# A change to a kernel

A Trainium2 kernel in raw Bass. Each change is traced through the code before it is run; then its result is given, and at the end why.

## The inputs

From the reference program:

~~~python
D_MODEL = 1024
BATCH = 1
SEQ = 512
DEPTH = 2
CHUNK = 64
Q_BLOCK = 128
N_BUCKETS = 32
MAX_DISTANCE = 128
EPS = 1e-6
A_HEADS = D_MODEL // 256
A_QK_DIM = 64
A_V_DIM = 2 * A_QK_DIM
A_WIDTH = A_HEADS * A_V_DIM
CONV_CH = D_MODEL // 2
CONV_WIDTH = 31
EVEN_IN = 3 * A_WIDTH + 2 * CONV_CH
GLA_HEADS = 4
GLA_KEY = D_MODEL // 2
GLA_VAL = D_MODEL
GLA_DK = GLA_KEY // GLA_HEADS
GLA_DV = GLA_VAL // GLA_HEADS
GATE_RANK = 16
GATE_TAU = 16.0
ODD_IN = 2 * GLA_KEY + 2 * GLA_VAL + GATE_RANK
PEER_HEADS = 8
N_KEYS = 128
N_EXPERTS = N_KEYS * N_KEYS
PEER_TOPK = 16
PEER_KEY_DIM = 256
PEER_HALF = PEER_KEY_DIM // 2
TOKEN_BLOCK = 128
kernel_name = "hybrid_diffattn_conformer_gla_peer"
_drawn_inputs = setup_inputs
def setup_inputs(seed: int = 0) -> dict:
    key = jax.random.key(seed)
    ks = iter(jax.random.split(key, 32))
    f32 = jnp.float32
    n_even = (DEPTH + 1) // 2
    n_odd = DEPTH // 2
    def nrm(shape, scale):
        return jax.random.normal(next(ks), shape, f32) * scale
    def gain(shape):
        return 1.0 + nrm(shape, 0.02)
    return {
        "x": nrm((BATCH, SEQ, D_MODEL), 1.0),
        "rel_bias": nrm((N_BUCKETS, A_HEADS), 0.1),
        "ln_mix": gain((DEPTH, D_MODEL)),
        "ln_ffn": gain((DEPTH, D_MODEL)),
        "even_w_in": nrm((n_even, D_MODEL, EVEN_IN), D_MODEL ** -0.5),
        "lam_q1": nrm((n_even, A_QK_DIM), 0.1),
        "lam_k1": nrm((n_even, A_QK_DIM), 0.1),
        "lam_q2": nrm((n_even, A_QK_DIM), 0.1),
        "lam_k2": nrm((n_even, A_QK_DIM), 0.1),
        "subln_g": gain((n_even, A_V_DIM)),
        "conv_w": nrm((n_even, CONV_WIDTH, CONV_CH), CONV_WIDTH ** -0.5),
        "conv_b": nrm((n_even, CONV_CH), 0.02),
        "conv_ln_g": gain((n_even, CONV_CH)),
        "conv_ln_b": nrm((n_even, CONV_CH), 0.02),
        "even_w_out": nrm((n_even, A_WIDTH + CONV_CH, D_MODEL), (A_WIDTH + CONV_CH) ** -0.5),
        "odd_w_in": nrm((n_odd, D_MODEL, ODD_IN), D_MODEL ** -0.5),
        "w_gate2": nrm((n_odd, GATE_RANK, GLA_KEY), GATE_RANK ** -0.5),
        "b_gate2": nrm((n_odd, GLA_KEY), 0.1),
        "gla_norm_g": gain((n_odd, GLA_DV)),
        "odd_w_out": nrm((n_odd, GLA_VAL, D_MODEL), GLA_VAL ** -0.5),
        "peer_w_query": nrm((DEPTH, D_MODEL, PEER_HEADS * PEER_KEY_DIM), D_MODEL ** -0.5),
        "peer_sub_keys": nrm((DEPTH, PEER_HEADS, 2, N_KEYS, PEER_HALF), PEER_HALF ** -0.5),
        "peer_u": nrm((DEPTH, N_EXPERTS, D_MODEL), D_MODEL ** -0.5),
        "peer_v": nrm((DEPTH, N_EXPERTS, D_MODEL), 0.25),
        "ln_final": gain((D_MODEL,)),
    }
def setup_inputs(seed=0):
    import zlib
    import numpy as np
    out = dict(_drawn_inputs(seed))
    spreads = {}
    factors = {'lam_q1': 63.302,
     'conv_ln_g': 2.825,
     'conv_ln_b': 3.035,
     'gla_norm_g': 14.551,
     'ln_final': 8.117,
     'ln_ffn': 3.034,
     'subln_g': 2.951}
    for name, (base, spread) in spreads.items():
        noise = np.random.default_rng([zlib.crc32(name.encode()), seed]).standard_normal(out[name].shape)
        drawn = base * np.exp(spread * noise) if base else spread * noise
        out[name] = __import__('jax').numpy.asarray(drawn.astype(out[name].dtype))
    for name, factor in factors.items():
        out[name] = (out[name] * factor).astype(out[name].dtype)
    return out
~~~

## The kernel

This version passes the check below. Parts that the changes do not touch are left out, as marked.

~~~python
import math
from contextlib import ExitStack
import numpy as np
import concourse.bass as bass
from concourse import mybir
F32 = mybir.dt.float32
BF16 = mybir.dt.bfloat16
U32 = mybir.dt.uint32
ALU = mybir.AluOpType
ACT = mybir.ActivationFunctionType
AX = mybir.AxisListType.X
P = 128
D = 1024
T = 512
KD = D // P
TT = T // P
# ... lines 17 to 19 left out
QK = 64
# ... lines 21 to 24 left out
CHUNK = 64
# ... lines 26 to 28 left out
TAU = 16.0
PH = 8
TOPK = 16
NK = 128
REL = 640
TPG = 4
NG = NK // TPG
STREAM = 2 * NK
RING = 8
CHK = 32
GT = 1
TD = T - GT * P
DT = TT - GT
NCK = TD // CHK
# ... lines 43 to 51 stand in the diff
C_CONVW = C_SUBG + 1
C_CONVB = C_CONVW + CT * TAPS
C_LNG = C_CONVB + CT
C_LNB = C_LNG + CT
C_GLAG = C_LNB + CT
C_LAM = C_GLAG + 2
NCOL = C_LAM + 4
K_ID = 0
# ... lines 60 to 67 left out
A_XS = 16384
A_PICK = 20480
A_X = A_PICK + 3 * TT * P
A_GR = A_X + 4096 + 3072 + 256
A_SMALL = A_GR + 2 * TPG * TD
A_RING = A_SMALL + 2176
# ... lines 74 to 80 stand in the diff
    skew_d = nc.dram_tensor("skew_scratch", [HEADS, P, REL], F32).ap()
    with ExitStack() as ctx:
        def sb(name, shape, dt=F32):
            return ctx.enter_context(nc.sbuf_tensor(name, shape, dt))
        def sem(name):
            return ctx.enter_context(nc.semaphore(name))
        x = sb("x_res", [P, TT, D])
        xnT = sb("xnT", [P, KD, T])
        xnh = sb("xnh", [P, KD, TD], BF16)
        xnl = sb("xnl", [P, KD, TD], BF16)
# ... lines 91 to 113 left out
        ps = ctx.enter_context(nc.psum_tensor("ps", [P, 8, 512], F32))
        def view(at, *shape):
            n = int(np.prod(shape))
            v = arena[:, at:at + n]
            if len(shape) == 1:
                return v
            names = "abcd"[:len(shape)]
            return v.rearrange(f"p ({' '.join(names)}) -> p {' '.join(names)}", **dict(zip(names[1:], shape[1:])))
        def viewb(at, *shape):
            n = int(np.prod(shape)) // 2
            v = arena[:, at:at + n].bitcast(BF16)
            names = "abcd"[:len(shape)]
            return v.rearrange(f"p ({' '.join(names)}) -> p {' '.join(names)}", **dict(zip(names[1:], shape[1:])))
        ident = const[:, K_ID:K_ID + P]
# ... lines 128 to 132 left out
        hi = viewb(A_HI, RING, D)
        lo = viewb(A_LO, RING, D)
        xs = view(A_XS, TT, D)
        xg = xs[:, 0]
        hst = [view(A_XS + D + TPG * TD * s, TPG, TD) for s in range(2)]
        hsf = [view(A_XS + D + TPG * TD * s, TPG * TD) for s in range(2)]
        picks = view(A_PICK, 3, TT, P)
        pk = viewb(A_GR + TPG * TD, 4, TD)
# ... lines 141 to 173 left out
        qk_w = view(A_X, KD * 2 * P + 2 * NK)
# ... lines 175 to 178 left out
        sc = view(o + 1024, TT, 2, NK)
        sc2 = view(o + 2048, TT, 2, NK)
# ... lines 181 to 192 left out
        ex = view(o + 512, TT * PH, TOPK)
        esm = view(o + 1024, TT * PH)
        erc = view(o + 1056, TT * PH)
        gt = view(o + 1088, TT, P)
        pos = [view(o + 1600 + 64 * s, TT * TOPK) for s in range(3)]
        eidx = view(o + 1792, P).bitcast(U32)
        hg = view(o + 1920, P)
        cf = view(o + 2048, P)
        assert o + 2176 <= A_RING
# ... lines 202 to 209 stand in the diff
        f_g = view(0, D)
        f_y = view(4096, TT, D)
        consts_in = sem("consts_in")
        x_in = [sem(f"x_in{tt}") for tt in range(TT)]
        lnf_in = sem("lnf_in")
# ... lines 215 to 267 left out
        tile_used = sem("tile_used")
        gelu_done = sem("gelu_done")
        h_out = [sem(f"h_out{s}") for s in range(2)]
# ... lines 271 to 275 left out
        topk_done = sem("topk_done")
        ge_sub = sem("ge_sub")
        ge_exp = sem("ge_exp")
        ge_ready = sem("ge_ready")
        pick_tr = sem("pick_tr")
        pick_i = sem("pick_i")
        oh_ready = sem("oh_ready")
        g_built = sem("g_built")
        g_read = sem("g_read")
        g_out = [sem(f"g_out{s}") for s in range(2)]
        gh_in = [sem(f"gh_in{s}") for s in range(2)]
        cf_ready = sem("cf_ready")
        chi_ready = sem("chi_ready")
        clo_ready = sem("clo_ready")
# ... lines 290 to 305 left out
        def _(sp):
# ... lines 307 to 320 left out
            def peer_loads(L):
                T0, G0 = STREAM * L, 2 * NG * L
# ... lines 323 to 326 left out
                def head_load(h):
                    sp.wait_ge(s_done, h + (PH * L + 1))
                    sp.dma_start(qk_w, wq_d[L, h]).then_inc(wq_in, 16)
                def stream_load(src, g, s):
                    sp.wait_ge(hi_ready, T0 + TPG * (g - 1))
                    sp.wait_ge(lo_ready, T0 + TPG * (g - 1))
                    sp.dma_start(rawf[s], src).then_inc(raw_in[s], 16)
                with sp.Fori(0, PH) as h:
                    head_load(h)
                    for s in range(2):
                        stream_load(u_d[L, h * 2 + (2 + s)], h * 2 + (2 + s), s)
                with sp.Fori(PH, 2 * PH - 1) as h:
# ... lines 339 to 361 stand in the diff
            sp.dma_start(skew_d.rearrange("h p r -> p h r"), m_tab).then_inc(tab_out, 16)
            sp.wait_ge(tab_out, 16)
            skewed = bass.AP(skew_d.tensor, P - 1, [[REL - 1, P], [P * REL, HEADS], [1, T]])
            sp.dma_start(m_bias, skewed).then_inc(bias_in, 16)
            for b in range(2, NB0):
# ... lines 367 to 372 left out
            sp.wait_ge(tile_used, STREAM + RING)
# ... lines 374 to 386 left out
        def _(pool):
            pool.memset(m_up[:, :, 0:TAPS - 1], 0.0).then_inc(pool_prep, 1)
            def gather(L, g):
# ... lines 390 to 392 left out
                if g < P and g % TOPK == 0:
                    pool.wait_ge(eidx_ready, PH * L + g // TOPK + 1)
                at = bass.IndirectOffsetOnAxis(ap=eidx[:, g % P:g % P + 1], axis=0)
                pool.indirect_dma_start(ring[n % NBUF], None, ur_d[L] if g < P else vr_d[L], at).then_inc(gat_in[n % NBUF], 16)
            for g in range(2 * P):
                gather(0, g)
            pool.wait_ge(tile_used, STREAM + RING)
# ... lines 400 to 404 left out
        def _(act):
            act.sem_inc(g_read, 2)
            act.sem_inc(gelu_done, 2)
            for s in range(2):
                act.dma_start(prime[s:s + 1], const_d[s:s + 1, 0:P]).then_inc(h_out[s], 16)
                act.dma_start(prime[2 + s:3 + s], const_d[s:s + 1, 0:P]).then_inc(g_out[s], 16)
            for s in range(2):
                act.wait_ge(h_out[s], 16)
                act.wait_ge(g_out[s], 16)
            def norm(k):
# ... lines 415 to 421 left out
                act.activation(std[:], ss[:], ACT.Sqrt, bias=epsc[:], scale=1.0 / D).then_inc(norm_std, 1)
            def norm_out(k):
                for kd in range(KD):
                    act.wait_ge(xt_done, KD * k + kd + 1)
                    act.activation(xnT[:, kd], ps[:, kd % 2], ACT.Copy,
                                   scale=cols[:, C_GAIN + KD * k + kd:C_GAIN + KD * k + kd + 1]).then_inc(xt_out, 1)
            unit = [0]
            def unit_out(dst, func=ACT.Copy, scale=1.0, rows=P):
# ... lines 430 to 432 left out
                act.activation(dst, ps[0:rows, j % 2], func, scale=scale).then_inc(p_free, 1)
            def mixer0():
# ... lines 435 to 437 left out
                act.activation(lame[:], ps[:, 7, 0:2], ACT.Exp).then_inc(setup_ev, 1)
# ... lines 439 to 454 left out
                def evac(u):
# ... lines 456 to 459 left out
                    act.activation(m_pT[:, u % 2, 0:n], ps[:, 6, 0:n], ACT.Copy).then_inc(pt_out, 1)
# ... lines 461 to 463 left out
                    act.activation(m_ao[:, u // HEADS, (u % HEADS) * DV:(u % HEADS + 1) * DV],
                                   ps[:, 7, (u % 2) * DV:(u % 2 + 1) * DV], ACT.Copy)
# ... lines 466 to 470 left out
                for u in range(16):
# ... lines 472 to 476 left out
                    if u == 8:
                        act.wait_ge(st_done, 2)
                        act.activation(m_std, ps[:, 1], ACT.Sqrt, bias=epsc[:], scale=1.0 / (CT * P)).then_inc(cstd_ready, 1)
                    if u == 11:
                        for ct in range(CT):
                            act.wait_ge(cn_ready, ct + 1)
                            act.activation(m_cat[:, CT + ct], m_y[:, ct], ACT.Silu, bias=cols[:, C_LNB + ct:C_LNB + ct + 1],
                                           scale=cols[:, C_LNG + ct:C_LNG + ct + 1]).then_inc(conv_out, 1)
                act.drain()
                act.activation(hstd[:], hss[:], ACT.Sqrt, bias=epsc[:], scale=1.0 / DV).then_inc(hstd_ready, 1)
            def mixer1():
# ... lines 488 to 490 left out
                for tt in range(TT):
# ... lines 492 to 494 left out
                    act.activation(g_rl[:, tt], ps[:, j % 2], ACT.Relu, scale=-1.0)
                    act.activation(g_ab[:, tt], ps[:, j % 2], ACT.Abs).then_inc(p_free, 1)
                act.drain()
                act.activation(g_ab, g_ab, ACT.Exp, scale=-1.0)
                act.drain()
                act.activation(g_ab, g_ab, ACT.Ln, bias=1.0).then_inc(lg_abs, 1)
                for h in range(HEADS):
                    unit_out(g_qT[:, h], scale=float(P) ** -0.5)
                for tt in range(TT):
                    unit_out(g_dec[:, tt], ACT.Exp, scale=-1.0 / TAU)
# ... lines 505 to 507 left out
                act.activation(dcy[:].rearrange("p h c -> p (h c)"), ps[:, j % 2, 0:HEADS * NCH], ACT.Exp,
                               scale=-1.0 / TAU).then_inc(p_free, 1)
# ... lines 510 to 523 left out
                act.activation(hstd[:], hss[:], ACT.Sqrt, bias=epsc[:], scale=1.0 / DVG).then_inc(hstd_ready, 1)
            def split_hi(n, s, first):
                if first is not None:
                    act.wait_ge(raw_in[s // TPG], first)
                act.wait_ge(tile_used, n + 1)
                act.activation(hi[:, s], raw[s // TPG][:, s % TPG], ACT.Copy).then_inc(hi_ready, 1)
            def peer(L):
                T0, G0 = STREAM * L, 2 * NG * L
                norm(2 * L + 1)
                norm_out(2 * L + 1)
                def ahead(n):
                    split_hi(T0 + n, n % RING, 8 * G0 + 16 * (n // RING + 1) if n % TPG == 0 else None)
                for n in range(TPG):
                    ahead(n)
                def tile(n, between=None):
# ... lines 539 to 545 stand in the diff
                    act.activation(hst[c % 2][:, n % TPG], ps[:, n % 2, 0:TD], ACT.Gelu_apprx_tanh).then_inc(gelu_done, 1)
                def h_store(c):
                    act.wait_ge(gelu_done, NK * L + TPG * (c + 1) + 2)
                    act.dma_start(h_d[c], hsf[c % 2]).then_inc(h_out[c % 2], 16)
                def queries_out(h):
                    act.wait_ge(q_done, h + (PH * L + 1))
                    act.activation(qT.rearrange("p a b -> p (a b)"), ps[:, 2:4].rearrange("p a b -> p (a b)"),
                                   ACT.Copy).then_inc(q_out, 1)
                def scores_out(h):
                    act.wait_ge(s_done, h + (PH * L + 2))
# ... lines 556 to 600 stand in the diff
            peer(0)
            mixer1()
            peer(1)
            norm(4)
        @block.vector
        def _(dve):
            dve.sem_inc(topk_done, 1)
            dve.sem_inc(clo_ready, 2)
# ... lines 609 to 612 left out
            dve.tensor_scalar(subg[:], cols[:, C_SUBG:C_SUBG + 1], 1.0 - LAM_INIT, None, ALU.mult)
            dve.tensor_tensor(lamp[:, 0:1], cols[0:QK, C_LAM:C_LAM + 1], cols[0:QK, C_LAM + 1:C_LAM + 2], ALU.mult)
            dve.tensor_tensor(lamp[:, 1:2], cols[0:QK, C_LAM + 2:C_LAM + 3], cols[0:QK, C_LAM + 3:C_LAM + 4], ALU.mult)
            for h in range(HEADS):
                last = dve.tensor_scalar(m_rbb[0:32, h], ones[0:32], relb[:, h:h + 1], None, ALU.mult)
            last.then_inc(prep, 1)
            def norm(k):
# ... lines 620 to 622 left out
                for tt in range(TT):
                    dve.tensor_scalar((m_xs if k == 0 else xs)[:, tt], x[:, tt], rstd[:, tt:tt + 1], None, ALU.mult).then_inc(xs_ready, 1)
# ... lines 625 to 635 left out
            def mixer0():
# ... lines 637 to 642 left out
                for pair in ((0, 1), (2, 3)):
                    for ct in pair:
                        dve.wait_ge(p_free, 4 * (ct // 2) + ct % 2 + 3)
                        u = m_up[:, ct, TAPS - 1:]
                        dve.tensor_tensor(u, u, m_sig[:, ct], ALU.mult)
                    for j in range(TAPS):
                        dve.drain()
                        for ct in pair:
                            w = cols[:, C_CONVW + ct * TAPS + j:C_CONVW + ct * TAPS + j + 1]
                            u = m_up[:, ct, j:j + T]
                            if j == 0:
                                last = dve.tensor_scalar(m_y[:, ct], u, w, cols[:, C_CONVB + ct:C_CONVB + ct + 1],
                                                         ALU.mult, ALU.add)
                            else:
                                last = dve.scalar_tensor_tensor(m_y[:, ct], u, w, m_y[:, ct], ALU.mult, ALU.add)
                last.then_inc(conv_done, 1)
                dve.wait_ge(setup_ev, 1)
                dve.scalar_tensor_tensor(nlam[:], lame[:, 1:2], -LAM_INIT, lame[:, 0:1], ALU.add, ALU.subtract)
# ... lines 661 to 663 left out
                def logits(u):
# ... lines 665 to 667 left out
                    for s in range(2):
                        dve.scalar_tensor_tensor(m_e[:, u % 2, s, 0:n], ps[:, 2 + 2 * (u % 2) + s, 0:n], QK ** -0.5,
                                                 m_bias[:, h, T - n:T], ALU.mult, ALU.add).then_inc(l_read, 1)
                    dve.drain()
                    dve.tensor_reduce(nmax[:, u, :], m_e[:, u % 2, :, 0:n], AX, ALU.max, negate=True).then_inc(nm_ready, 1)
                def combine(u):
# ... lines 674 to 680 left out
                    dve.scalar_tensor_tensor(e1, e1, einv[:, u, 0:1], e2, ALU.mult, ALU.add).then_inc(p_ready, 1)
                logits(0)
                for u in range(16):
                    if u == 0:
                        dve.wait_ge(st_done, 1)
                        for ct in range(CT):
                            dve.scalar_tensor_tensor(m_y[:, ct], ps[:, 0], -1.0 / (CT * P), m_y[:, ct],
                                                     ALU.mult, ALU.add).then_inc(yc_ready, 1)
# ... lines 689 to 697 left out
                    if u == 10:
                        for ct in range(CT):
                            dve.tensor_tensor(m_y[:, ct], m_y[:, ct], m_rs, ALU.mult).then_inc(cn_ready, 1)
# ... lines 701 to 703 left out
                for u in range(16):
                    a = m_ao[:, u // HEADS, (u % HEADS) * DV:(u % HEADS + 1) * DV]
                    dve.tensor_scalar(a, a, hrstd[:, u:u + 1], None, ALU.mult).then_inc(heads_ready, 1)
                for h in range(HEADS):
                    dve.wait_ge(tr_done, h + 1)
                    dve.tensor_scalar(m_cat[:, h], ps[:, 2 + h % 2], subg[:, 0:1], None, ALU.mult).then_inc(tr_free, 1)
                project_out(0)
            def mixer1():
# ... lines 712 to 714 left out
                for tt in range(TT):
                    dve.wait_ge(p_free, U0 + 1 + TT + HEADS + TT + 1 + tt + 1)
                    dve.tensor_tensor(g_k[:, tt], g_k[:, tt], g_dec[:, tt], ALU.mult).then_inc(kdec_ready, 1)
                for c in range(NCH):
                    for h in range(HEADS):
# ... lines 720 to 724 left out
                        else:
                            dve.wait_ge(st_ready, HEADS * (c - 1) + h + 1)
                            dve.scalar_tensor_tensor(g_st[:, c, h], g_st[:, c - 1, h], dcy[:, h, c:c + 1], kv,
                                                     ALU.mult, ALU.add).then_inc(st_ready, 1)
                for tt in range(TT):
                    dve.wait_ge(go_ss, HEADS * (tt + 1))
                    dve.wait_ge(p_free, U0 + 1 + TT + HEADS + TT + 1 + TT + 2 * TT + 2 * TT)
                    for b in range(2):
                        g = g_g[:, tt, b * 512:(b + 1) * 512]
                        dve.tensor_tensor(g, g, ps[:, 4 + 2 * (tt % 2) + b], ALU.mult).then_inc(go_out, 1)
# ... lines 735 to 737 left out
                for tt in range(TT):
                    for h in range(HEADS):
                        g = g_g[:, tt, h * DVG:(h + 1) * DVG]
                        dve.tensor_scalar(g, g, hrstd[:, tt * HEADS + h:tt * HEADS + h + 1], None,
                                          ALU.mult).then_inc(heads_ready, 1)
                for kd in range(KD):
                    dve.wait_ge(tr_done, HEADS + kd + 1)
                    dve.tensor_scalar(g_oT[:, kd], ps[:, 2 + kd % 2], cols[:, C_GLAG + kd % 2:C_GLAG + kd % 2 + 1], None,
                                      ALU.mult).then_inc(tr_free, 1)
                project_out(1)
            def split_lo(n, s, first):
# ... lines 749 to 751 left out
                dve.tensor_tensor(lo[:, s], raw[s // TPG][:, s % TPG], hi[:, s], ALU.subtract).then_inc(lo_ready, 1)
            def peer(L):
                T0, G0 = STREAM * L, 2 * NG * L
                norm(2 * L + 1)
                for kd in range(KD):
# ... lines 757 to 759 left out
                    dve.tensor_tensor(xnl[:, kd], xnT[:, kd, GT * P:T], xnh[:, kd], ALU.subtract).then_inc(xn_split, 1)
                def ahead(n):
                    split_lo(T0 + n, n % RING, 8 * G0 + 16 * (n // RING + 1) if n % TPG == 0 else None)
# ... lines 763 to 773 left out
                def dots(count):
                    for _ in range(count):
                        if taken[0] < P:
                            row, g = taken_in()
                            dve.tensor_tensor_reduce(row, row, xg, 1.0, 0.0, ALU.mult, ALU.add,
                                                     hg[:, g:g + 1]).then_inc(gat_free, 1)
                            if taken[0] == P:
                                dve.drain().then_inc(hg_ready, 1)
                def sums(count):
                    for _ in range(count):
                        if taken[0] < 2 * P:
                            row, g = taken_in()
                            dve.scalar_tensor_tensor(x[:, 0], row, cf[:, g:g + 1], x[:, 0], ALU.mult, ALU.add).then_inc(gat_free, 1)
                            dve.drain()
                for h in range(PH):
                    pairs = [(tt, s) for tt in range(TT) for s in range(2)]
                    ahead(RING * h + 4)
                    ahead(RING * h + 5)
                    if h:
                        dots(HEAD_DOTS // 2)
                    dve.wait_ge(s_out, h + (PH * L + 1))
                    ahead(RING * h + 6)
# ... lines 796 to 805 left out
                    ahead(RING * h + 7)
# ... lines 807 to 809 left out
                    for first, rows, width in ((0, 4, TOPK), (4, TOPK - 4, 4)):
                        a = val[:, :, 0, first:first + rows].unsqueeze(3).to_broadcast([P, TT, rows, width])
                        b = val[:, :, 1, 0:width].unsqueeze(2).to_broadcast([P, TT, rows, width])
                        at = 0 if first == 0 else 80
                        dve.tensor_tensor(cand[:, :, at:at + rows * width].rearrange("p t (a b) -> p t a b", a=rows),
# ... lines 815 to 818 left out
                    ahead(RING * h + 8)
# ... lines 820 to 826 left out
                    ahead(RING * h + 9)
# ... lines 828 to 830 left out
                    dve.tensor_copy(picks[:, 2, :, h * TOPK:(h + 1) * TOPK], cval)
                    dve.drain()
                    ci = cidx.rearrange("p a k -> p (a k)").bitcast(U32)
                    side, shift, low = [p.bitcast(U32) for p in pos]
                    dve.tensor_scalar(side, ci, 6, None, ALU.logical_shift_right)
                    dve.drain()
                    dve.tensor_scalar(shift, side, -2.0, 4.0, ALU.mult, ALU.add)
                    dve.tensor_scalar(low, side, -12.0, 15.0, ALU.mult, ALU.add)
                    dve.drain()
                    dve.tensor_tensor(side, ci, shift, ALU.logical_shift_right)
                    dve.tensor_tensor(rank[1].bitcast(U32), ci, low, ALU.bitwise_and)
                    ahead(RING * h + 10)
# ... lines 843 to 845 left out
                    for s in range(2):
# ... lines 847 to 852 left out
                        dve.tensor_tensor(mul.rearrange("p (a k) r -> p a k r", a=TT), e4, ix, ALU.mult)
                        if s == 0:
                            ahead(RING * h + 11)
                        dve.drain()
                        last = dve.tensor_reduce(picks[:, s, :, h * TOPK:(h + 1) * TOPK],
                                                 mul.rearrange("p (a k) r -> p a k r", a=TT), AX, ALU.add)
                    last.then_inc(topk_done, 1)
                    dve.drain()
# ... lines 861 to 872 stand in the diff
                dve.reciprocal(erc, esm)
# ... lines 874 to 884 stand in the diff
                    return v.unsqueeze(2).to_broadcast([P, BT // 2, P, 2])
                def hots(b):
                    hot = [oh[:, k, b % 2].rearrange("p (a n c) -> p a n c", n=P, c=2) for k in range(3)]
                    every = iota_2[:].unsqueeze(1).to_broadcast([P, BT // 2, P, 2])
                    dve.wait_ge(g_built, NB * L + b + 1)
                    dve.tensor_tensor(hot[1], every, along(1, b), ALU.is_equal)
                    dve.tensor_tensor(hot[0], every, along(0, b), ALU.is_equal)
# ... lines 892 to 928 stand in the diff
                    dve.wait_ge(out_done, DT * L + tt)
                    xp = x[:, tt].rearrange("p (a b) -> p a b", a=2)
                    dve.tensor_tensor(xp, xp, ps[:, 2 * tt:2 * tt + 2], ALU.add).then_inc(x_new, 1)
            mixer0()
            peer(0)
# ... lines 934 to 939 left out
            for tt in range(TT):
                dve.scalar_tensor_tensor(f_y[:, tt], x[:, tt], rstd[:, tt:tt + 1], f_g, ALU.mult,
                                         ALU.mult).then_inc(xs_ready, 1)
        @block.tensor
        def _(pe):
            pe.sem_inc(tile_used, RING)
# ... lines 946 to 949 left out
            def norm(k):
                for kd in range(KD):
                    if kd >= 2:
                        pe.wait_ge(xt_out, KD * k + kd - 1)
                    for tt in range(TT):
                        if kd == 0:
                            pe.wait_ge(xs_ready, TT * k + tt + 1)
                        last = pe.transpose(ps[:, kd % 2, tt * P:(tt + 1) * P], (m_xs if k == 0 else xs)[:, tt, kd * P:(kd + 1) * P], ident)
# ... lines 958 to 967 left out
            def by_columns(b, c, cols_of=P):
                arrived(b)
                bank = unit_bank()
                at = slice(c * P, c * P + cols_of)
                for kd in range(KD):
                    last = pe.matmul(bank[0:cols_of], wblk[b % 2][:, kd, at], xnT[:, kd], start=kd == 0, stop=kd == KD - 1)
                last.then_inc(p_done, 1)
            def by_tokens(b, tt):
                arrived(b)
                bank = unit_bank()
                at = slice(tt * P, (tt + 1) * P)
                for kd in range(KD):
                    last = pe.matmul(bank, xnT[:, kd, at], wblk[b % 2][:, kd], start=kd == 0, stop=kd == KD - 1)
                last.then_inc(p_done, 1)
            def project_out(b0, src, order):
                for dh in range(2):
                    b = b0 + dh
                    arrived(b)
                    for tt in range(TT):
# ... lines 987 to 990 left out
                        at = slice(tt * P, (tt + 1) * P)
                        for n, (kd, done, count) in enumerate(order):
                            if dh == 0 and tt == 0:
                                pe.wait_ge(done, count)
                            last = pe.matmul(ps[:, j % 2], src[:, kd, at], wblk[b % 2][:, kd], start=n == 0, stop=n == KD - 1)
                        last.then_inc(o_done, 1)
            def mixer0():
# ... lines 998 to 1013 left out
                def logits(u):
# ... lines 1015 to 1018 left out
                    for s in range(2):
                        at = slice(s * QK, (s + 1) * QK)
# ... lines 1021 to 1061 left out
            def mixer1():
# ... lines 1063 to 1090 left out
                for c in range(NCH):
                    at = slice((c % 2) * CHUNK, (c % 2 + 1) * CHUNK)
                    for hp in range(2):
# ... lines 1094 to 1096 left out
                        for h in (2 * hp, 2 * hp + 1):
                            last = pe.matmul(ps[:, 2 + n % 2, (h % 2) * DVG:(h % 2 + 1) * DVG],
                                             g_k[at, c // 2, h * P:(h + 1) * P], g_v[at, c // 2, h * DVG:(h + 1) * DVG],
                                             start=True, stop=True)
                        last.then_inc(kv_done, 1)
                for tt in range(TT):
# ... lines 1103 to 1105 left out
                    for h in range(HEADS):
                        for c in range(2):
                            at = slice(c * CHUNK, (c + 1) * CHUNK)
                            last = pe.matmul(ps[at, 4 + 2 * (tt % 2) + h // 2, (h % 2) * DVG:(h % 2 + 1) * DVG],
# ... lines 1110 to 1112 left out
                for kd in range(KD):
                    for tt in range(TT):
# ... lines 1115 to 1117 left out
                        last = pe.transpose(ps[:, 2 + kd % 2, tt * P:(tt + 1) * P], g_g[:, tt, kd * P:(kd + 1) * P], ident)
                    last.then_inc(tr_done, 1)
                project_out(b + 1, g_oT, [(kd, tr_free, HEADS + kd + 1) for kd in range(KD)])
            def peer(L):
                T0 = STREAM * L
                norm(2 * L + 1)
                pe.wait_ge(xn_split, KD * (L + 1))
                def tile(first, j):
                    n = first + (T0 + j)
                    pe.wait_ge(hi_ready, n + 1)
                    pe.wait_ge(lo_ready, n + 1)
                    pe.wait_ge(gelu_done, first + (NK * L + j + 1))
                    j %= RING
                    for kd in range(KD):
                        uh = hi[:, j, kd * P:(kd + 1) * P]
                        ul = lo[:, j, kd * P:(kd + 1) * P]
                        pe.matmul(ps[:, j % 2, 0:TD], uh, xnh[:, kd], start=kd == 0, stop=False)
                        pe.matmul(ps[:, j % 2, 0:TD], uh, xnl[:, kd], start=False, stop=False)
                        last = pe.matmul(ps[:, j % 2, 0:TD], ul, xnh[:, kd], start=False, stop=kd == KD - 1)
                    last.then_inc(tile_used, 1)
                with pe.Fori(0, PH) as h:
                    tile(h * RING, 0)
                    pe.wait_ge(wq_in, h * 16 + 16 * (PH * L + 1))
                    for s in range(2):
                        at = slice(s * P, (s + 1) * P)
                        for kd in range(KD):
                            last = pe.matmul(ps[:, 2 + s], wq[:, kd, at], xnT[:, kd], start=kd == 0, stop=kd == KD - 1)
                    last.then_inc(q_done, 1)
                    tile(h * RING, 1)
                    pe.wait_ge(q_out, h + (PH * L + 1))
                    for tt in range(TT):
                        for s in range(2):
                            at = (tt * 2 + s) % 4
                            last = pe.matmul(ps[:, 4 + tt // 2, at * P:(at + 1) * P], qT[:, s, tt * P:(tt + 1) * P], sk[:, s],
                                             start=True, stop=True)
# ... lines 1153 to 1168 stand in the diff
                    pe.wait_ge(g_read, n + 1)
                    hot = [oh[:, k, b % 2].rearrange("p (a n c) -> p a n c", n=P, c=2) for k in range(3)]
                    for t in range(BT):
                        g = ps[:, 2 + 2 * (b % 2) + t // 4, (t % 4) * P:(t % 4 + 1) * P]
                        first, high, low = [k[:, t // 2, :, t % 2] for k in hot]
# ... lines 1174 to 1184 stand in the diff
                def group(i, s, end):
                    pe.wait_ge(clo_ready, i * 2 + (NG * L + s + 3))
                    for q in range(TPG):
                        slot = TPG * s + q
                        n = i * RING + (T0 + NK + slot)
                        pe.wait_ge(hi_ready, n + 1)
                        pe.wait_ge(lo_ready, n + 1)
                        for tt in range(DT):
                            ch = chi[s][:, q, tt * P:(tt + 1) * P]
                            cl = clo[s][:, q, tt * P:(tt + 1) * P]
                            for c, v in ((ch, hi), (ch, lo), (cl, hi)):
                                for dh in range(2):
                                    last = pe.matmul(ps[:, 2 + 2 * tt + dh], c, v[:, slot, dh * 512:(dh + 1) * 512],
                                                     start=False, stop=end and q == TPG - 1 and c is cl)
                            if end and q == TPG - 1 and tt < DT - 1:
                                last.then_inc(out_done, 1)
                        last.then_inc(tile_used, 1)
                with pe.Fori(0, NG // 2 - 1) as i:
                    for s in range(2):
                        group(i, s, False)
                group(NG // 2 - 1, 0, False)
                group(NG // 2 - 1, 1, True)
# ... lines 1207 to 1211 left out
def kernel(**inputs):
# ... lines 1213 to 1246 left out
    wq = arr("peer_w_query").reshape(2, KD, P, PH, 2 * P).transpose(0, 3, 2, 1, 4).reshape(2, PH, P, -1)
    sk = arr("peer_sub_keys").transpose(0, 1, 4, 2, 3).reshape(2, PH, P, -1)
    wq = np.concatenate([wq, sk], axis=3)
    u = arr("peer_u").reshape(2, NK, NG, TPG, KD, P).transpose(0, 2, 5, 3, 4, 1).reshape(2, NG, P, TPG * D)
    v0, v1 = arr("peer_v").reshape(2, NK, NG, TPG * D)
# ... lines 1252 to 1256 left out
    for name, a in dict(x=arr("x")[0], cols=cols, const=const, hot=hot, relb=arr("rel_bias"), wmix=wmix, wz=wz,
# ... lines 1258 to 1261 left out
        aps.append(nc.dram_tensor(f"in_{name}", a.shape, mybir.dt.from_np(a.dtype), kind="ExternalInput").ap())
# ... lines 1263 to 1266 left out
~~~

## The check

Each version is built for the chip and then run in the instruction-level simulator with its race detector on. The run must end, and the outputs must be finite and agree with the reference within bounds. A version can fail by a data race, a semaphore race, a deadlock, NaN or inf, wrong values, a read of memory that it has not written, or a refusal by the build. The simulator fills memory that was never written with NaN and refuses most reads of bytes that still belong to an earlier tile.

## Change 1, to the kernel above

~~~diff
--- before.py
+++ after.py
@@ -43,9 +43,11 @@
 BT = 8
 NB = TD // BT
 NBUF = 5
-HEAD_DOTS = 7
+NST = NCK - 2
+B0 = NK // 2 + 8
+HEAD_DOTS = 9
 V_DOTS = 5
-HG_GROUP = 3
+HG_GROUP = 5
 CAND = 128
 C_GAIN = 0
 C_SUBG = C_GAIN + 4 * KD
@@ -74,7 +76,7 @@
 ARENA = A_RING + NBUF * D
 def build(nc, x_d, cols_d, const_d, hot_d, relb_d, wmix_d, wz_d, wg2_d, wq_d, u_d, ur0_d, ur1_d, v0_d, v1_d,
           gffn_d, lnf_d, out_d):
-    gate_d = nc.dram_tensor("gate_scratch", [NG, P, NCK, TPG * CHK], F32).ap()
+    gate_d = nc.dram_tensor("gate_scratch", [NG, P, NST, TPG * CHK], F32).ap()
     h_d = nc.dram_tensor("h_scratch", [NG, P, TPG * TD], F32).ap()
     ur_d, v_d = (ur0_d, ur1_d), (v0_d, v1_d)
     vr_d = [v.rearrange("n g (q d) -> (n g q) d", q=TPG) for v in v_d]
@@ -202,8 +204,8 @@
         gst = [xnT[:].rearrange("p k t -> p (k t)").rearrange("p (g q) -> p g q", g=NG), view(A_X, NG, TPG * CHK)]
         oh = viewb(A_X + 4096, 3, 2, BT * P)
         gr_at = [A_GR, A_GR + TPG * TD]
-        gr = [view(at, NCK, TPG, CHK) for at in gr_at]
-        grf = [view(at, NCK, TPG * CHK) for at in gr_at]
+        gr = [view(at, NST, TPG, CHK) for at in gr_at]
+        grf = [view(at, NST, TPG * CHK) for at in gr_at]
         c_at = [A_X + 4096, A_X + 4096 + TPG * TD]
         chi = [viewb(at, TPG, TD) for at in c_at]
         clo = [viewb(at + TPG * TD // 2, TPG, TD) for at in c_at]
@@ -339,23 +341,22 @@
                     for s in range(2):
                         stream_load(u_d[L, h * 2 + (2 + s)], h * 2 + (2 + s), s)
                 for s in range(2):
-                    stream_load(v_d[L][:, s], NG + s, s)
-                def gh_load(i, s):
-                    g = i * 2 + s
-                    sp.wait_ge(clo_ready, NG * L + g + 1)
-                    sp.dma_start(grf[s][:, 0:NCK - 1], gate_d[g][:, 0:NCK - 1]).then_inc(gh_in[s], 16)
-                    sp.dma_start(hsf[s], h_d[g]).then_inc(gh_in[s], 16)
-                sp.wait_ge(g_out[0], 16 * (NCK // 2 * (L + 1) + 1))
-                sp.wait_ge(g_out[1], 16 * ((NCK // 2 - 1) * (L + 1) + 1))
-                sp.wait_ge(h_out[0], 16 * (16 * (L + 1) + 1))
-                sp.wait_ge(h_out[1], 16 * (16 * (L + 1)))
-                gh_load(0, 0)
-                sp.wait_ge(h_out[1], 16 * (16 * (L + 1) + 1))
-                gh_load(0, 1)
+                    stream_load(v_d[L][:, NG - 2 + s], NG + s, s)
+                def gates_load(g, s):
+                    sp.dma_start(grf[s], gate_d[g]).then_inc(gh_in[s], 16)
+                for s in range(2):
+                    sp.wait_ge(g_out[s], 16 * (NST // 2 * (L + 1) + 1))
+                gates_load(NG - 2, 0)
+                sp.wait_ge(g_read, NB * (L + 1) + 2)
+                gates_load(NG - 1, 1)
+                for s in range(2):
+                    sp.wait_ge(h_out[s], 16 * ((NG // 2 - 1) * (L + 1) + 1))
                 with sp.Fori(0, NG // 2 - 1) as i:
                     for s in range(2):
-                        stream_load(v_d[L][:, i * 2 + (2 + s)], i * 2 + (NG + 2 + s), s)
-                        gh_load(i + 1, s)
+                        stream_load(v_d[L][:, i * 2 + s], i * 2 + (NG + 2 + s), s)
+                        sp.wait_ge(clo_ready, i * 2 + (NG * L + s + 3))
+                        gates_load(i * 2 + s, s)
+                        sp.dma_start(hsf[s], h_d[i * 2 + s]).then_inc(gh_in[s], 16)
             for b in range(2):
                 block_load(b)
             sp.wait_ge(tab_ready, HEADS)
@@ -539,7 +540,7 @@
                     c = n // TPG
                     ahead(n + TPG)
                     if n % TPG == 0:
-                        act.wait_ge(h_out[c % 2], 16 * (16 * L + c // 2 + 1))
+                        act.wait_ge(h_out[c % 2], 16 * ((NG // 2 - 1) * L + c // 2 + 1))
                     if between:
                         between(n // RING)
                     act.wait_ge(tile_used, T0 + n + 1 + RING)
@@ -556,45 +557,45 @@
                     act.wait_ge(topk_done, h + (PH * L + 1))
                     act.activation(sc.rearrange("p a s n -> p (a s n)"), ps[:, 4:6].rearrange("p a b -> p (a b)"),
                                    ACT.Copy).then_inc(s_out, 1)
-                for n in range(NK // 2):
-                    tile(n, {1: queries_out, 2: scores_out}.get(n % RING))
-                    if n % TPG == TPG - 1:
-                        h_store(n // TPG)
-                act.wait_ge(ge_sub, L + 1)
-                act.activation(ex, ex, ACT.Exp).then_inc(ge_exp, 1)
-                for k in range(2):
-                    act.wait_ge(pick_tr, 3 * L + k + 1)
-                    act.activation(pk[:, k], ps[:, 6, 0:TD], ACT.Copy).then_inc(pick_i, 1)
                 def gates_out(b):
                     c, at = b // 4, 2 + 2 * (b % 2)
                     act.wait_ge(g_built, NB * L + b + 3)
                     if b % 4 == 0:
-                        act.wait_ge(g_out[c % 2], 16 * ((NCK // 2 - c % 2) * L + c // 2 + 1))
+                        act.wait_ge(g_out[c % 2], 16 * (NST // 2 * L + c // 2 + 1))
                     act.activation(gst[c % 2].rearrange("p g (q t) -> p (g q) t", q=TPG)[:, :, (b % 4) * BT:(b % 4 + 1) * BT],
                                    ps[:, at:at + 2].rearrange("p a (t n) -> p n (a t)", t=4),
                                    ACT.Copy).then_inc(g_read, 1)
-                    if b % 4 == 3 and c < NCK - 1:
+                    if b % 4 == 3 and c < NST:
                         act.wait_ge(g_read, NB * L + b + 3)
                         act.dma_start(gate_d[:, :, c].rearrange("g p q -> p g q"), gst[c % 2]).then_inc(g_out[c % 2], 16)
-                for n in range(NK // 2, NK):
-                    tile(n)
-                    k, b = n // TPG - NK // 2 // TPG, n % TPG
-                    if b < 3:
-                        gates_out(3 * k + b)
-                    if n % TPG == TPG - 1:
-                        h_store(n // TPG)
-                def group(g):
-                    s = g % 2
-                    act.wait_ge(cf_ready, NG * L + g + 1)
-                    act.wait_ge(tile_used, T0 + NK + TPG * (g + 1))
+                def high(k):
+                    s = k % 2
+                    act.wait_ge(cf_ready, NG * L + k + 1)
+                    act.wait_ge(tile_used, T0 + NK + TPG * (k + 1))
                     act.activation(chi[s].rearrange("p a b -> p (a b)"), hst[s].rearrange("p a b -> p (a b)"),
                                    ACT.Copy).then_inc(chi_ready, 1)
-                    if g + 1 < NG:
+                for n in range(NK):
+                    tile(n, {1: queries_out, 2: scores_out}.get(n % RING) if n < NK // 2 else None)
+                    if B0 <= n < B0 + NB:
+                        gates_out(n - B0)
+                    if n % TPG == TPG - 1 and n // TPG < NG - 2:
+                        h_store(n // TPG)
+                    if n == NK // 2 + 3:
+                        act.wait_ge(pick_tr, 3 * L + 1)
+                        act.activation(pk[:, 0], ps[:, 6, 0:TD], ACT.Copy)
+                        act.wait_ge(pick_tr, 3 * L + 2)
+                        act.activation(pk[:, 1], ps[:, 5, 0:TD], ACT.Copy).then_inc(pick_i, 1)
+                        act.wait_ge(ge_sub, L + 1)
+                        act.activation(ex, ex, ACT.Exp).then_inc(ge_exp, 1)
+                    if n == NK - 2:
+                        high(0)
+                for k in range(NG):
+                    if k:
+                        high(k)
+                    if k + 1 < NG:
                         for q in range(TPG):
-                            ahead(NK + TPG * (g + 1) + q)
-                for g in range(NG):
-                    group(g)
-                    if g == HG_GROUP:
+                            ahead(NK + TPG * (k + 1) + q)
+                    if k == HG_GROUP:
                         act.wait_ge(hg_ready, L + 1)
                         act.activation(hg, hg, ACT.Gelu_apprx_tanh).then_inc(hg_act, 1)
             mixer0()
@@ -861,12 +862,14 @@
                     at = slice(h * TOPK, (h + 1) * TOPK)
                     dve.scalar_tensor_tensor(eidx[:, at], picks[:, 0, 0, at], float(NK), picks[:, 1, 0, at],
                                              ALU.mult, ALU.add).then_inc(eidx_ready, 1)
-                    if h:
+                    if 0 < h < PH - 1:
                         dots(HEAD_DOTS - HEAD_DOTS // 2)
                 dve.drain()
                 pv = picks[:, 2].rearrange("p a (h k) -> p (a h) k", h=PH)
                 top = pv[:, :, 0:1].to_broadcast([P, TT * PH, TOPK])
                 dve.tensor_tensor(ex, pv, top, ALU.subtract).then_inc(ge_sub, 1)
+                ahead(NK // 2 + 4)
+                ahead(NK // 2 + 5)
                 dve.wait_ge(ge_exp, L + 1)
                 dve.tensor_reduce(esm, ex, AX, ALU.add)
                 dve.drain()
@@ -874,11 +877,12 @@
                 dve.drain()
                 dve.tensor_tensor(gt.rearrange("p a (h k) -> p (a h) k", h=PH), ex,
                                   erc.unsqueeze(2).to_broadcast([P, TT * PH, TOPK]), ALU.mult).then_inc(ge_ready, 1)
+                ahead(NK // 2 + 6)
                 dve.wait_ge(pick_tr, 3 * L + 3)
                 dve.tensor_copy(pk[:, 2], ps[:, 7, 0:TD])
                 dve.drain()
                 dve.tensor_tensor(pk[:, 3], ps[:, 7, 0:TD], pk[:, 2], ALU.subtract)
-                dve.wait_ge(pick_i, 2 * L + 2)
+                dve.wait_ge(pick_i, L + 1)
                 dve.drain()
                 def along(k, b):
                     v = pk[:, k, b * BT:(b + 1) * BT].rearrange("p (a c) -> p a c", c=2)
@@ -892,37 +896,52 @@
                     dve.drain()
                     dve.tensor_tensor(hot[2], hot[1], along(3, b), ALU.mult)
                     dve.tensor_tensor(hot[1], hot[1], along(2, b), ALU.mult).then_inc(oh_ready, 1)
-                for n in range(NK // 2, NK):
-                    k, b = n // TPG - NK // 2 // TPG, n % TPG
-                    if b < 3:
-                        hots(3 * k + b)
+                def scale(k):
+                    s, g = k % 2, (k + NG - 2) % NG
+                    if k < 2:
+                        dve.wait_ge(gelu_done, NK * L + TPG * (g + 1) + 2)
+                    dve.wait_ge(gh_in[s], (32 * (NG // 2) - 16) * L + 16 + 32 * (k // 2))
+                    h4 = hst[s].rearrange("p q (c t) -> p q c t", t=CHK)
+                    early = h4[:, :, 0:NST]
+                    dve.tensor_tensor(early, early, gr[s].rearrange("p c q t -> p q c t"), ALU.mult)
+                    dve.wait_ge(g_read, NB * (L + 1) + 2)
+                    for c in range(2):
+                        late = h4[:, :, NST + c]
+                        dve.tensor_tensor(late, late, gst[c][:, g].rearrange("p (q t) -> p q t", q=TPG), ALU.mult)
+                    dve.drain().then_inc(cf_ready, 1)
+                def low(k):
+                    dve.wait_ge(chi_ready, NG * L + k + 1)
+                    dve.tensor_tensor(clo[k % 2], hst[k % 2], chi[k % 2], ALU.subtract).then_inc(clo_ready, 1)
+                for n in range(NK // 2 + 3, NK):
+                    if B0 <= n < B0 + NB:
+                        hots(n - B0)
                     ahead(n + TPG)
-                    dots(1)
-                def group(g):
-                    s = g % 2
-                    dve.wait_ge(gh_in[s], 32 * (16 * L + g // 2 + 1))
-                    h4 = hst[s].rearrange("p q (c t) -> p q c t", t=CHK)
-                    early = h4[:, :, 0:NCK - 1]
-                    dve.tensor_tensor(early, early, gr[s][:, 0:NCK - 1].rearrange("p c q t -> p q c t"), ALU.mult)
-                    dve.wait_ge(g_read, NB * (L + 1) + 2)
-                    late = h4[:, :, NCK - 1]
-                    dve.tensor_tensor(late, late, gst[1][:, g].rearrange("p (q t) -> p q t", q=TPG), ALU.mult)
-                    dve.drain().then_inc(cf_ready, 1)
-                    dve.wait_ge(chi_ready, NG * L + g + 1)
-                    dve.tensor_tensor(clo[s], hst[s], chi[s], ALU.subtract).then_inc(clo_ready, 1)
-                    if g + 1 < NG:
+                    if n == NK - 3:
+                        scale(0)
+                    if B0 <= n < B0 + NB:
+                        dots(1 if n % 3 else 0)
+                    elif n >= B0:
+                        dots(2)
+                low(0)
+                for k in range(NG):
+                    if k:
+                        scale(k)
+                        if k > HG_GROUP:
+                            sums(1)
+                        else:
+                            dots(1)
+                        low(k)
+                    if k + 1 < NG:
                         for q in range(TPG):
-                            ahead(NK + TPG * (g + 1) + q)
-                for g in range(NG):
-                    group(g)
-                    if g < HG_GROUP:
-                        dots(V_DOTS)
+                            ahead(NK + TPG * (k + 1) + q)
+                    if k < HG_GROUP:
+                        dots(V_DOTS - 1)
                     else:
-                        if g == HG_GROUP:
+                        if k == HG_GROUP:
                             dve.wait_ge(hg_act, L + 1)
                             dve.tensor_tensor(cf, hg, gt[:, 0], ALU.mult)
                             dve.drain()
-                        sums(V_DOTS)
+                        sums(V_DOTS - 1)
                 assert taken[0] == 2 * P
                 dve.drain().then_inc(x_new, 1)
                 for tt in range(GT, TT):
@@ -1153,16 +1172,18 @@
                     last.then_inc(s_done, 1)
                     for j in range(2, RING):
                         tile(h * RING, j)
-                pe.wait_ge(topk_done, PH * (L + 1) + 1)
-                for k in range(3):
-                    if k == 1:
-                        pe.wait_ge(pick_i, 2 * L + 1)
-                    if k == 2:
-                        pe.wait_ge(ge_ready, L + 1)
-                    for tt in range(GT, TT):
-                        src = picks[:, k, tt] if k < 2 else gt[:, tt]
-                        last = pe.transpose(ps[:, 6 + k // 2, (tt - GT) * P:(tt - GT + 1) * P], src, ident)
-                    last.then_inc(pick_tr, 1)
+                for j in range(RING):
+                    tile(0, NK // 2 + j)
+                    if j == RING // 2 - 1:
+                        pe.wait_ge(topk_done, PH * (L + 1) + 1)
+                        for k in range(2):
+                            for tt in range(GT, TT):
+                                last = pe.transpose(ps[:, 6 - k, (tt - GT) * P:(tt - GT + 1) * P], picks[:, k, tt], ident)
+                            last.then_inc(pick_tr, 1)
+                pe.wait_ge(ge_ready, L + 1)
+                for tt in range(GT, TT):
+                    last = pe.transpose(ps[:, 7, (tt - GT) * P:(tt - GT + 1) * P], gt[:, tt], ident)
+                last.then_inc(pick_tr, 1)
                 def batch(first, b):
                     n = first + (NB * L + b)
                     pe.wait_ge(oh_ready, n + 1)
@@ -1174,11 +1195,12 @@
                         pe.matmul(g, first, high, start=True, stop=False)
                         last = pe.matmul(g, first, low, start=False, stop=True)
                     last.then_inc(g_built, 1)
-                with pe.Fori(0, 2) as i:
-                    for j in range(NK // 4):
-                        tile(i * (NK // 4), NK // 2 + j)
-                        if j % TPG < 3:
-                            batch(i * (NB // 2), j // TPG * 3 + j % TPG)
+                with pe.Fori(0, NB // RING) as i:
+                    for j in range(RING):
+                        tile(i * RING, B0 + j)
+                        batch(i * RING, j)
+                for j in range(RING):
+                    tile(0, NK - RING + j)
                 pe.wait_ge(g_read, NB * (L + 1) + 2)
                 for b in range(2, 8):
                     pe.matmul(ps[:, b], zeros[:, 0:P], zeros[:], start=True, stop=False)
~~~

### Trace

1. Hunks in order.
 - Constants: NST = 10, B0 = 72, HEAD_DOTS = 9, HG_GROUP = 5.
 - gate_d and gr/grf shrink to NST chunks.
 - SP: v groups are taken in the order 30, 31, 0, 1, ...; gates_load is split from the h load. Semaphores: g_out, g_read, h_out, clo_ready, gh_in.
 - ACT: new h_out count, gates_out one per tile from n = 72, pick copies from banks 6 and 5 at n = 67, high(0) at n = 126.
 - DVE: the last head loses its second dots call. New ahead(68), (69), (70) sit around the softmax, the loop starts at 67, and scale/low replace group.
 - PE: tiles 64..71, with the transposes of picks after j = 3 and the transpose of gt after j = 7. Six trips of eight tiles with batches follow, then tiles 120..127.

2. Constants and shapes. TD = 384, NCK = 12, NB = 48, NG = 32. Tiles with batches are 72..119, which is 6 trips of 8. gr[s] now takes 10*128 = 1280 words of its 1536-word place. Chunks 10 and 11 stay in gst[0] and gst[1], and scale reads `gst[c][:, g]` for `NST + c`. Both chunks are written by gates_out, and `dve.wait_ge(g_read, NB * (L + 1) + 2)` covers all 48 batches on top of the prime of 2. The names and bytes agree.

3. g_out. Is a stage overwritten while its DMA still reads it? At chunk 10, ACT waits for 16*(5L + 5 + 1), which is the prime plus five stores of even parity, so chunk 8 has landed. Chunk 11 does the same for chunk 9. SP waits for 16*(5(L+1) + 1) on both parities. In layer 1, chunk 0 waits for 96, which is where layer 0 ended. The counts close.

4. h_out. Stores run for c < 30, fifteen per parity. Tile 0 of c = 30 waits for 16*(15L + 15 + 1), so the store of c = 28 is done before hst[0] is rewritten. SP waits for the same total before reading h_d. Groups 30 and 31 stay in hst[0] and hst[1], which is what scale(0) and scale(1) take, since (k+30)%32 = 30 and 31.

5. gh_in. One DMA of 16 comes first, then 15 pairs of 32, so 496 per layer and slot. scale waits for 496L + 16 + 32*(k//2): 16 at k = 0, 48 at k = 2, 496 at k = 30. The pair for k = 2i+s+2 is issued after clo_ready reaches 2i+s+3 (+32L), which is low(2i+s) complete. ACT's high read the same hst earlier, and low waited for it. No overwrite arises.

6. chi over oh. chi[0] begins at A_X + 4096, where oh lives. high(0) waits for tile_used T0 + 132; with the prime of 8 this is tiles up to 123 complete. Batch 47 precedes tile 120 on PE, and the Trainium skill's TensorE page states that matmuls start and complete in program order. The oh reads are finished, so this overlap is safe.

7. Bank 5. Transpose k = 1 writes `ps[:, 5]` after `pe.wait_ge(topk_done, PH * (L + 1) + 1)`. The last head's scores_out read banks 4 and 5 before that top-k ran, so the bank is free. Batch 1 rewrites bank 5 only after oh_ready, which follows `dve.wait_ge(pick_i, L + 1)`, and pick_i rises on the later of the two in-order ACT copies.

8. The stream around the picks, layer 0 (T0 = 0). Question: does every PE tile before the gt transpose find its lo half?
 - PE runs `for j in range(RING): tile(0, NK // 2 + j)`. tile waits `pe.wait_ge(lo_ready, n + 1)`, so tile 64 needs 65, tile 67 needs 68, tile 70 needs 71 and tile 71 needs 72.
 - DVE's head loop calls ahead(RING*h + 4) up to ahead(RING*h + 11). At h = 0 these are 4..11, at h = 3 they are 28..35, at h = 7 they are 60..67. Each ahead raises lo_ready by 1, so it stands at 68 after the heads.
 - After ge_sub come `ahead(NK // 2 + 4)` and `ahead(NK // 2 + 5)`, elements 68 and 69, so lo_ready is 70. DVE then waits for ge_exp.

9. ge_exp. ACT reaches n = 67, having issued hi for 68..71 at n = 64..67. It then waits for pick_tr 1 and 2. PE gives these after j = 3, where tile 67 needs lo_ready 68, already met. ACT then sees ge_sub and runs Exp. DVE goes on, computes gt with ge_ready, and calls `ahead(NK // 2 + 6)`, element 70. lo_ready becomes 71.

10. The next DVE line is `dve.wait_ge(pick_tr, 3 * L + 3)`. The third increment of pick_tr comes from the transpose of gt, placed on PE after the whole j loop: `pe.wait_ge(ge_ready, L + 1)`, transposes, `last.then_inc(pick_tr, 1)`. The loop's last tile, j = 7, is tile 71 and waits for lo_ready 72. The 72nd increment is ahead(71), and its only place is the first trip of `for n in range(NK // 2 + 3, NK)`, where n = 67 gives ahead(n + TPG) = ahead(71). That loop stands after the pick_tr wait in the same DVE stream.

11. Could an offset in the counts open this? Initialisation lines of DVE and PE are partly left out. The printed uses fix the origin, however. stream_load for group 2 waits for lo_ready T0 + 4 before overwriting the raw slot of group 0, whose four splits are 0..3; an initial extra count would let it overwrite unread data. The printed aheads run consecutively from 4, so the omitted earlier ones supply 0..3. For pick_tr, ACT's first bank copy waits for 1 and DVE's bank 7 read for 3, matching three transposes. An initial value there would release the reads early. No other engine increments either semaphore in the printed code; ACT's ahead raises only hi_ready.

12. The cycle: PE at tile 71 waits for DVE's split of element 71; DVE waits for PE's third pick_tr, issued after tile 71. ACT holds at tile 71 on tile_used 80 and cannot help. SP stream loads only fill raw, so they do not break it either.

13. Remaining places. hots starts at n = 72, and `ahead(n + TPG)` continues with no gap to 131. scale(0) at n = 125 and high(0) at n = 126 need only loads and stores already issued. The v order matches g: stream groups NG and NG+1 carry 30 and 31. These places add no earlier fault.

14. Weighing: the counts for g_out, h_out, gh_in and the chi overlap close. The lo_ready/pick_tr cycle is met in layer 0 on every schedule, as both waits are in fixed streams and short by exactly one split. The forecast is a hang, before any output is written.

Verdict before the run: it deadlocks (chance of passing: 3 in 100).

### Result

The version deadlocked.

~~~text
DeadlockException: Deadlock detected!
simulate(): machine quiescent with 7 timeline(s) still parked — deadlock:
  Core 0: PE waits for DVE, DVE waits for PE.
  The program has branches, so an instruction said to be still to come may never run.
  Core 0: PE is stuck at I-12280 (EventSemaphore, just before kernel.py:1153): lo_ready (Sem160) is 71 and must be >= 72. DVE I-6921 (TensorTensor, kernel.py:753) would add 1, but comes 4 instructions after I-6915, where DVE is stuck; 440 more instructions would add to it.
  Core 0: DVE is stuck at I-6915 (TensorCopy, kernel.py:882): pick_tr (Sem174) is 2 and must be >= 3. PE I-12308 (Matmult, kernel.py:1185) would add 1, but comes 27 instructions after I-12280, where PE is stuck; 3 more instructions would add to it.
  Core 0: PL is stuck at I-689 (RegisterMove, just before kernel.py:397): gat_free (Sem193) is 58 and must be >= 59. DVE I-15554 (ISA, kernel.py:779) would add 1, but comes 24 instructions after I-6915, where DVE is stuck; 453 more instructions would add to it.
  Core 0: SP is stuck at I-15436 (FusedRegOps, just before kernel.py:335): lo_ready (Sem160) is 71 and must be >= 72. DVE I-6921 (TensorTensor, kernel.py:753) would add 1, but comes 4 instructions after I-6915, where DVE is stuck; 440 more instructions would add to it.
  Core 0: ACT is stuck at I-3194 (Activation, kernel.py:547): tile_used (Sem161) is 79 and must be >= 80. PE I-12304 (Matmult, kernel.py:1155) would add 1, but comes 24 instructions after I-12280, where PE is stuck; 80 more instructions would add to it.
~~~

## Trying a fix

Step 10 found this fault, and step 12 closes the cycle: PE stands at `lo_ready` 71 of 72 and DVE at `pick_tr` 2 of 3. The repair can supply split 71 before that DVE wait, then start the loop at 68 so that no split runs twice.

~~~diff
--- before.py
+++ after.py
@@ -879,4 +879,5 @@
                                   erc.unsqueeze(2).to_broadcast([P, TT * PH, TOPK]), ALU.mult).then_inc(ge_ready, 1)
                 ahead(NK // 2 + 6)
+                ahead(NK // 2 + 7)
                 dve.wait_ge(pick_tr, 3 * L + 3)
                 dve.tensor_copy(pk[:, 2], ps[:, 7, 0:TD])
@@ -913,5 +914,5 @@
                     dve.wait_ge(chi_ready, NG * L + k + 1)
                     dve.tensor_tensor(clo[k % 2], hst[k % 2], chi[k % 2], ALU.subtract).then_inc(clo_ready, 1)
-                for n in range(NK // 2 + 3, NK):
+                for n in range(NK // 2 + 4, NK):
                     if B0 <= n < B0 + NB:
                         hots(n - B0)
~~~

ACT issues hi for 71 at n = 67 before it waits for the picks, so split 71 needs nothing later. PE then finishes tile 71 and transposes gt. The dropped trip n = 67 held only that split, so the dots still total 128 and the splits run on from 72. The main risk is a second fault, hidden so far, in the gate stages, the reordered V stream or the chi overlap; their printed counts close. Chance of passing: 87 in 100.

The patched version passed the check.

The run confirms that split 71 in front of the `pick_tr` wait ends the hang and that no second fault shows in the gate stages, the V stream or the chi overlap; the patched version was not run on a chip. The patch cures the fault. It keeps the placement of all three transposes and adds no wait; DVE only copies `pk[:, 2]` after one more split. The waits inside `split_lo` stand in left-out lines (749 to 751), so that split 71 needs nothing later is not fully shown by the printed code; the passing run bears it out.

## Why change 1 failed

An increment placed behind a wait in one stream cannot serve a wait on which that first wait depends. The rule comes from the code, where each engine's order is fixed. Before the change, PE transposed `gt` right after the heads and before tile 64, so DVE's `pick_tr` wait depended on no split past the heads.

A chip would hang too (not run): these are plain semaphore waits, and the Trainium skill's page on debugging hangs names unsatisfiable waits as a cause.

The trace in hindsight. The forecast of a hang was right. Step 10 decided it, on the counts of steps 8 and 9, and these hold. Step 12 also gave ACT's wait for `tile_used` 80, which the message confirms.

Step 11 leaned on left-out lines for the first four splits and the semaphore origins; the message's values of 71 and 2 agree with it. Steps 3 to 7 and 13 concern counts and overlaps that lie mostly after the hang, so the first result does not test them. The patched version keeps those lines, apart from the loop's start, and passed. One sentence of step 13 is too short: `scale(0)` also waits for `gelu_done` and for every batch in `g_read`, and `high(0)` waits for `cf_ready` and `tile_used`, which are neither loads nor stores. Its finding that these places add no fault stands.

To carry over. When a transpose or other producer is moved behind a run of streamed tiles, count the splits its consumer has issued before its wait, and compare with what the last tile in front of the producer needs.
